# A change to a kernel

A Trainium2 kernel in raw Bass. Each change is traced through the code before it is run; then its result is given, and at the end why.

## The inputs

From the reference program:

~~~python
D_MODEL = 1024
BATCH = 1
SEQ = 256
DEPTH = 1
HEAD_DIM = 64
MOBA_HEADS = 8
FOX_HEADS = 8
A_WIDTH = MOBA_HEADS * HEAD_DIM
B_WIDTH = FOX_HEADS * HEAD_DIM
ROPE_DIM = HEAD_DIM // 4
ROPE_THETA = 500000.0
MOBA_BLOCK = 256
MOBA_TOPK = 3
MOBA_Q_CHUNK = 64
Q_BLOCK = 128
FORGET_BIAS_CENTER = 3.0
PEER_HEADS = 8
PEER_NKEYS = 128
PEER_NEXPERTS = PEER_NKEYS * PEER_NKEYS
PEER_KEY_DIM = 256
PEER_HALF = PEER_KEY_DIM // 2
PEER_TOPK = 16
PEER_TOKEN_CHUNK = 128
IN_COLS = 3 * A_WIDTH + 3 * B_WIDTH + FOX_HEADS + 2 * D_MODEL
RMS_EPS = 1e-6
DEPTH_2 = 2
CHUNK = 64
N_META = 16
N_A = DEPTH_2 // 2
N_B = DEPTH_2 - N_A
D_FF = 2816
POOL_WINDOWS = (2, 4, 8, 16)
N_POOL_GROUPS = len(POOL_WINDOWS)
POOL_GROUP = D_MODEL // N_POOL_GROUPS
N_HEADS = 8
QK_NOPE = 64
QK_ROPE = 32
V_HEAD = 64
KV_RANK = 256
Q_RANK = 384
ROPE_THETA_2 = 10000.0
EPS = 1e-6
_drawn_inputs = setup_inputs
def setup_inputs(seed=0):
    out = dict(first_inputs(seed))
    for name, value in second_inputs(seed + 1).items():
        if name != "x":
            out[name + "_2"] = value
    return out
def setup_inputs(seed=0):
    import zlib
    import numpy as np
    out = dict(_drawn_inputs(seed))
    spreads = {}
    factors = {'norm_mix_g': 2.83,
     'kv_in_norm_2': 3.988,
     'kv_latent_norm_2': 4.242,
     'q_latent_norm_2': 5.737}
    for name, (base, spread) in spreads.items():
        noise = np.random.default_rng([zlib.crc32(name.encode()), seed]).standard_normal(out[name].shape)
        drawn = base * np.exp(spread * noise) if base else spread * noise
        out[name] = __import__('jax').numpy.asarray(drawn.astype(out[name].dtype))
    for name, factor in factors.items():
        out[name] = (out[name] * factor).astype(out[name].dtype)
    return out
~~~

## The kernel

This version passes the check below. Parts that the changes do not touch are left out, as marked.

~~~python
import numpy as np
import concourse.bass as bass
from concourse import mybir
from contextlib import ExitStack
P = 128
D = 1024
KT = D // P
SEQ = 256
TT = SEQ // P
HD = 64
HEADS = 8
NH1 = 2 * HEADS
# ... lines 13 to 17 left out
L = META + SEQ
DFF = 2816
FT = DFF // P
FFNS = 4
PIECE = FT // 2 * P
# ... lines 23 to 29 left out
SLOT = 2304
RING = 4
BANKS = 4
# ... lines 33 to 89 left out
QKV_CHUNKS = 12
CHUNK, ATILE, VTILE, AFULL, VFULL = (first_of(c) for c in range(1, 6))
G_MIX, G_FIN1, G_FFN1, G_MIX2, G_FFN2, G_KVIN, G_OUT, G_PSC, G_KVL, G_QL, G_ALL = (
# ... lines 93 to 96 left out
def build(nc, a):
# ... lines 98 to 103 left out
    with ctx:
        def sb(name, shape, dt=f32, stack=ctx):
            return stack.enter_context(nc.sbuf_tensor(name, shape, dt))
        def sem(name):
            return ctx.enter_context(nc.semaphore(name))
        tables = sb("tables", [P, C_ALL])
        gains = sb("gains", [P, G_ALL])
# ... lines 111 to 120 left out
        ring = sb("ring", [P, RING, SLOT])
# ... lines 122 to 124 left out
        meta = sb("meta", [META, D])
# ... lines 126 to 129 left out
        h_tok = sb("h_tok", [P, TT, D], stack=one)
        xn_tok = sb("xn_tok", [P, TT, D], stack=one)
        turned = ExitStack()
        gain_ffn = sb("gain_ffn", [P, D], stack=turned)
# ... lines 134 to 137 left out
        onehot_j = sb("onehot_j", [P, 2, HALF_J, GROUP], bf16, stack=one)
        onehot_i = sb("onehot_i", [P, 2, KEYS, GROUP], bf16, stack=one)
        iota8 = sb("iota8", [P, KEYS, GROUP], bf16, stack=one)
# ... lines 141 to 153 stand in the diff
        split = ExitStack()
        mix_hi = sb("mix_hi", [P, KT, SEQ], f32r, stack=split)
        mix_lo = sb("mix_lo", [P, KT, SEQ], f32r, stack=split)
        split.close()
        untransposed = ExitStack()
        y_tok = sb("y_tok", [P, TT, D], stack=untransposed)
# ... lines 160 to 199 left out
        coef = sb("coef", [P, 2 * SEQ], stack=peer)
        coef_hi = sb("coef_hi", [P, 2, 2 * SEQ], f32r, stack=peer)
        coef_lo = sb("coef_lo", [P, 2, 2 * SEQ], f32r, stack=peer)
# ... lines 203 to 208 stand in the diff
        wide = ExitStack()
# ... lines 210 to 216 stand in the diff
        ckv = sb("ckv", [P, 2, L], stack=att)
        ckn = sb("ckn", [P, 2, L], stack=att)
        krope = sb("krope", [P, 3, ROPE2], stack=att)
# ... lines 220 to 241 left out
        abank = [ctx.enter_context(nc.psum_tensor(f"act_bank{i}", [P, 512], f32)) for i in range(BANKS)]
        vbank = [ctx.enter_context(nc.psum_tensor(f"dve_bank{i}", [P, 512], f32)) for i in range(BANKS)]
# ... lines 244 to 246 left out
        chunk_full = [sem(f"chunk_full{i}") for i in range(RING)]
        chunk_done = sem("chunk_done")
        hi_made = sem("hi_made")
        lo_made = sem("lo_made")
        hidden_hi_made = sem("hidden_hi_made")
        hidden_ready = sem("hidden_ready")
        act_full = sem("act_full")
        dve_full = sem("dve_full")
        act_emptied = sem("act_emptied")
        dve_emptied = sem("dve_emptied")
# ... lines 257 to 276 left out
        h_stored = [sem(f"h_stored{i}") for i in range(RING)]
        h_full = [sem(f"h_full{i}") for i in range(RING)]
# ... lines 279 to 283 left out
        coef_made = sem("coef_made")
        coef_hi_made = sem("coef_hi_made")
        coef_lo_made = sem("coef_lo_made")
# ... lines 287 to 292 stand in the diff
        krope_copied = sem("krope_copied")
        krope_ready = sem("krope_ready")
        qrope_ready = sem("qrope_ready")
# ... lines 296 to 301 left out
        def _(sp):
            sp.dma_start(h_tok[:, :, :], a["x"].rearrange("(t p) n -> p t n", p=P)).then_inc(x_loaded, 16)
            sp.dma_start(tables[:, :], a["tables"]).then_inc(small_loaded, 16)
            sp.dma_start(gains[:, :], a["gains"]).then_inc(small_loaded, 16)
# ... lines 306 to 309 left out
            def load(chunk, more, src):
                slot = chunk % RING
                if chunk >= RING:
                    sp.wait_ge(chunk_done, chunk + more - RING + 1)
                sp.dma_start(ring[:, slot, 0:src.shape[-1]], src).then_inc(chunk_full[slot], 16)
            def stream(stage, src, n, skip=0):
                c0 = CHUNK[stage] + skip
# ... lines 317 to 335 left out
            def store_h(i, j):
                sp.wait_ge(act_emptied, 4 * i + (ATILE["peer_h"] + j + 1))
                sp.dma_start(of_experts(a["h_scratch"], i, j), hbuf[:, j, :]).then_inc(h_stored[j], 16)
            c0 = CHUNK["peer_h"]
# ... lines 340 to 345 left out
            c0 = CHUNK["peer_v"]
# ... lines 347 to 375 left out
        def _(pool):
            def split_lo(c, nth, i):
                for m in range(EXPERTS_C):
                    w = slice(m * D, (m + 1) * D)
                    pool.wait_ge(half_hi_made, 8 * i + (2 * nth + m + 1))
                    nc.gpsimd.tensor_tensor(w_lo[:, c % 2, w], ring[:, c % RING, w], w_hi[:, c % 2, w].bitcast(f32),
                                            ALU.subtract).then_inc(half_lo_made, 1)
            for stage, n in (("gates", 8), ("peer_q", 8), ("peer_h", EC)):
                with pool.Fori(0, n // 4) as i:
                    for j in range(4):
                        split_lo(CHUNK[stage] + j, SPLIT[stage] + j, i)
            pool.wait_ge(pickT_ready, 1)
            for half in range(2):
                with pool.Fori(0, GROUPS // 4) as i:
                    for j in range(4):
                        pool.wait_ge(matched_j, 4 * i + (GROUPS * half + j + 1))
                        toks = bass.ds(4 * GROUP * i + GROUP * j, GROUP)
                        nc.gpsimd.tensor_tensor(
                            gated[:, j % 2, 2, :, :], onehot_j[:, j % 2, :, :],
                            gateT[:, 2, toks].unsqueeze(1).to_broadcast([P, HALF_J, GROUP]), ALU.mult).then_inc(gated_j, 1)
# ... lines 396 to 401 stand in the diff
            def a_tile(n, more=0):
                if n >= BANKS:
                    pe.wait_ge(act_emptied, n + more - BANKS + 1)
                return abank[n % BANKS]
            def v_tile(n, more=0):
                if n >= BANKS:
                    pe.wait_ge(dve_emptied, n + more - BANKS + 1)
                return vbank[n % BANKS]
            def arrived(c, turns=0):
                pe.wait_ge(chunk_full[c % RING], 16 * (c // RING + 1) + 16 * turns)
                return ring[:, c % RING, :]
# ... lines 413 to 423 left out
            pe.wait_ge(dve_emptied, VTILE["mix_T"] + 4)
# ... lines 425 to 435 left out
            def qkv_chunk(j, i):
                c = CHUNK["qkv"] + j
                pe.wait_ge(lo_made, 4 * i + (j + 1))
# ... lines 439 to 445 left out
            def by_halves(stage, j, i, hi, lo, more=0):
                c = CHUNK[stage] + j
                for m in range(2):
                    pe.wait_ge(half_lo_made, 8 * i + (2 * (SPLIT[stage] + j) + m + 1))
# ... lines 450 to 468 left out
            pe.wait_ge(act_emptied, ATILE["forget"])
# ... lines 470 to 477 left out
            def qk(h, n, n_turned):
# ... lines 479 to 483 left out
                for t in range(TT):
                    seen = (t + 1) * P
# ... lines 486 to 542 left out
            pe.wait_ge(act_emptied, ATILE["scores"])
# ... lines 544 to 591 left out
            with pe.Fori(0, HALF_C // 4 - 1) as i:
# ... lines 593 to 595 left out
            with pe.Fori(0, HALF_C // 4 - 1) as i:
# ... lines 597 to 601 left out
            turn_tokens(lambda t, k: xn_tok[:, t, k * P:(k + 1) * P], VTILE["embed_T"], None)
            bank = v_tile(VTILE["embed_T"] + 4)
# ... lines 604 to 606 left out
            last.then_inc(dve_full, 1)
            def norm_mean(stage, seen):
                pe.wait_ge(sq_seen, seen)
# ... lines 610 to 638 stand in the diff
                        bank = v_tile(nv + j, 4 * i)
# ... lines 640 to 652 stand in the diff
                g = d // 2
                if d % 2 == 0:
                    pe.wait_ge(pooled_ready, g + 1)
                bank = v_tile(VTILE["pool"] + d)
                for k in range(2):
# ... lines 658 to 668 stand in the diff
                for k in range(KT):
                    last = mm(bank[:, 0:L], w[:, k, c * P:(c + 1) * P], un[:, k, :], start=(k == 0), stop=(k == KT - 1))
                last.then_inc(dve_full, 1)
# ... lines 672 to 679 left out
            mm(a_tile(ATILE["kv_norm"])[:, 0:L], mean_kv[:, :], latsum[:, :], start=True, stop=True).then_inc(act_full, 1)
# ... lines 681 to 691 left out
                last.then_inc(act_full, 1)
            for t, (t0, nt) in enumerate(TOKS2):
                bank = a_tile(ATILE["ukv"] + HEADS + t)
# ... lines 695 to 704 stand in the diff
                bank = v_tile(VTILE["dq"] + c)
                for k in range(KT):
                    last = mm(bank[:, 0:L], w[:, k, (c % 2) * P:(c % 2 + 1) * P], un[:, k, :],
# ... lines 708 to 710 left out
            mm(a_tile(ATILE["q_norm"])[:, 0:L], mean_q[:, :], latsum[:, :], start=True, stop=True).then_inc(act_full, 1)
# ... lines 712 to 721 left out
            pe.wait_ge(act_emptied, ATILE["mla"])
# ... lines 723 to 728 left out
            def qk2(h, n, n_turned):
                pe.wait_ge(dve_emptied, n_turned + 1)
                bank, col = v_tile(n), 0
                for t, (t0, nt) in enumerate(TOKS2):
                    seen = t0 + nt
# ... lines 734 to 749 left out
            def weigh_values2(h, n, n_turned):
                pe.wait_ge(act_emptied, n_turned + 2)
# ... lines 752 to 773 left out
            pe.wait_ge(dve_emptied, VTILE["o_T"])
# ... lines 775 to 779 left out
            pe.wait_ge(dve_emptied, VTILE["w_o"])
            for d in range(KT):
                w = arrived(CHUNK["w_o"] + d // 4)[:, 0:2048].rearrange("p (k n) -> p k n", k=4)
                bank = v_tile(VTILE["w_o"] + d)
# ... lines 784 to 793 stand in the diff
            def token_norm(turn):
                for t in range(TT):
                    nc.scalar.activation(xn_tok[:, t, :], h_tok[:, t, :], ACT.Square,
                                         accum_out=sumsq[:, 2 * turn + t:2 * turn + t + 1]).then_inc(sumsq_ready, 1)
                act.wait_ge(sumsq_ready, 2 * (turn + 1))
                nc.scalar.activation(rms_tok[:, 2 * turn:2 * turn + 2], sumsq[:, 2 * turn:2 * turn + 2], ACT.Sqrt,
                                     bias=eps[:, 0:1], scale=1.0 / D).then_inc(rms_ready, 1)
            def split_hi(c, width, more=0):
                act.wait_ge(chunk_full[c % RING], 16 * (c // RING + 1) + 4 * more)
                if c >= 2:
                    act.wait_ge(chunk_done, more + (c - 1))
                nc.scalar.activation(w_hi[:, c % 2, 0:width], ring[:, c % RING, 0:width], ACT.Copy).then_inc(hi_made, 1)
            def split_halves(stage, j, i=0):
                c, nth = CHUNK[stage] + j, SPLIT[stage] + j
                act.wait_ge(chunk_full[c % RING], 16 * (c // RING + 1) + 16 * i)
                for m in range(2):
                    if m == 1 or (stage != "peer_v" and j < 2):
# ... lines 811 to 813 left out
                    w = slice(m * D, (m + 1) * D)
                    nc.scalar.activation(w_hi[:, c % 2, w], ring[:, c % RING, w], ACT.Copy).then_inc(half_hi_made, 1)
# ... lines 816 to 819 left out
            def empty_chunk(stage, j, i, func, out):
                act.wait_ge(chunk_done, 4 * i + (CHUNK[stage] + j + 1))
                nc.scalar.activation(out, abank[(ATILE[stage] + j) % BANKS][:, :].rearrange("p (t n) -> p t n", t=2), func)\
                    .then_inc(act_emptied, 1)
# ... lines 824 to 837 left out
            nc.scalar.activation(zf[:, 0, :], abank[ATILE["forget"] % BANKS][0:HEADS, 0:SEQ], ACT.Identity,
                                 bias=b_forget[:, 0:1]).then_inc(act_emptied, 1)
            act.wait_ge(act_emptied, ATILE["forget"] + 1)
            nc.scalar.activation(zf[:, 1, :], zf[:, 0, :], ACT.Abs).then_inc(forget_step, 1)
            act.wait_ge(forget_step, 1)
            nc.scalar.activation(zf[:, 2, :], zf[:, 1, :], ACT.Exp, scale=-1.0).then_inc(forget_step, 1)
# ... lines 844 to 849 left out
            def exps(h):
                act.wait_ge(negmax_ready, h + 1)
                for t in range(TT):
                    seen = (t + 1) * P
# ... lines 854 to 856 left out
            def empty_probs(h):
# ... lines 858 to 860 left out
                nc.scalar.activation(probT1[:, h % 2, :, :].rearrange("p g n -> p (g n)"),
                                     abank[(ATILE["attend"] + h) % BANKS][:, 0:3 * P], ACT.Copy).then_inc(act_emptied, 1)
# ... lines 863 to 867 left out
            act.wait_ge(dve_emptied, VTILE["peer_T"])
# ... lines 869 to 874 left out
            for n in range(8):
# ... lines 876 to 879 left out
                nc.scalar.activation(scores[:, n // 4, 512 * (n % 4):512 * (n % 4 + 1)],
                                     abank[(ATILE["scores"] + n) % BANKS][:, :], ACT.Copy).then_inc(act_emptied, 1)
            def gelu(j, i):
                act.wait_ge(chunk_done, 4 * i + (CHUNK["peer_h"] + j + 1))
                nc.scalar.activation(hbuf[:, j, :], abank[(ATILE["peer_h"] + j) % BANKS][:, :], ACT.Gelu)\
                    .then_inc(act_emptied, 1)
# ... lines 886 to 902 left out
            for half in range(2):
                with act.Fori(0, GROUPS // 4) as i:
                    for j in range(4):
                        act.wait_ge(act_full, 4 * i + (AFULL[f"gates{half}"] + j + 1))
                        nc.scalar.activation(
                            gate_m[:, :, bass.ds(4 * GROUP * i + GROUP * j, GROUP)].rearrange("p k t -> p t k"),
                            abank[(ATILE[f"gates{half}"] + j) % BANKS][:, :].rearrange("p (t k) -> p t k", t=GROUP),
                            ACT.Copy).then_inc(act_emptied, 1)
                def split_coef(nth, i):
# ... lines 912 to 914 left out
                    nc.scalar.activation(coef_hi[:, c % 2, :], coef[:, :], ACT.Copy).then_inc(coef_hi_made, 1)
                with act.Fori(0, HALF_C // 4 - half) as i:
# ... lines 917 to 923 left out
            split_hi(CHUNK["ffn0"], 2048)
            act.wait_ge(dve_emptied, VTILE["peer_v"] + 4)
            token_norm(2)
            def norm_rms(stage, which=0):
                act.wait_ge(act_full, AFULL[stage] + 1)
                nc.scalar.activation(rms[:, which, :], abank[ATILE[stage] % BANKS][:, 0:L], ACT.Sqrt,
                                     bias=eps[:, 0:1]).then_inc(act_emptied, 1)
# ... lines 931 to 964 stand in the diff
                    act.wait_ge(chunk_done, CHUNK["ukv"] + 1)
                else:
                    act.wait_ge(act_full, AFULL["ukv"] + n + 1)
                bank = abank[(ATILE["ukv"] + n) % BANKS]
                if n < HEADS:
                    out, src = KallT[0:QKN, n, :], bank[0:HD, 0:L]
                else:
# ... lines 972 to 978 stand in the diff
            for n in range(6):
                t, half = n // 2, n % 2
# ... lines 981 to 985 left out
                nc.scalar.activation(q_tok[0:nt, t, 4 * half:4 * half + 4, :].rearrange("p h n -> p (h n)"),
                                     abank[(ATILE["uq"] + n) % BANKS][0:nt, 0:384], ACT.Copy).then_inc(act_emptied, 1)
            def exps2(h):
                act.wait_ge(negmax_ready, NH1 + 2 * (h + 1))
                for t, (t0, nt) in enumerate(TOKS2):
                    nc.scalar.activation(prob2[0:nt, h % 2, t, 0:t0 + nt], score2[0:nt, h % 2, t, 0:t0 + nt], ACT.Exp,
                                         bias=stat2[0:nt, 1, h, t:t + 1], scale=QHD ** -0.5,
                                         accum_out=stat2[0:nt, 2, h, t:t + 1]).then_inc(exp_done, 1)
            def empty_probs2(h):
# ... lines 995 to 998 left out
                nc.scalar.activation(probT2m[:, h % 2, :], abank[(ATILE["mla"] + n) % BANKS][0:META, 0:L],
                                     ACT.Copy).then_inc(act_emptied, 1)
                act.wait_ge(act_full, AFULL["mla"] + n + 2)
                nc.scalar.activation(probT2[:, h % 2, :, :].rearrange("p g n -> p (g n)"),
                                     abank[(ATILE["mla"] + n + 1) % BANKS][:, 0:3 * P], ACT.Copy).then_inc(act_emptied, 1)
            for i in range(HEADS + 1):
                if i < HEADS:
                    exps2(i)
# ... lines 1007 to 1012 stand in the diff
        @block.vector
        def _(dve):
            v = nc.vector
            steps = [0]
            def then(ins):
                steps[0] += 1
                ins.then_inc(dstep, 1)
                dve.wait_ge(dstep, steps[0])
            v.memset(ones[:, :], 1.0).then_inc(consts_set, 1)
            v.memset(mean_d[:, :], 1.0 / D).then_inc(consts_set, 1)
# ... lines 1023 to 1025 left out
            def token_norm(turn, gain=None):
                dve.wait_ge(rms_ready, turn + 1)
                then(v.reciprocal(rstd_tok[:, 2 * turn:2 * turn + 2], rms_tok[:, 2 * turn:2 * turn + 2]))
                for t in range(TT):
                    s = rstd_tok[:, 2 * turn + t:2 * turn + t + 1]
                    if gain is None:
                        v.tensor_scalar(xn_tok[:, t, :], h_tok[:, t, :], s, None, ALU.mult).then_inc(xn_ready, 1)
                    else:
                        v.scalar_tensor_tensor(xn_tok[:, t, :], h_tok[:, t, :], s, gain, ALU.mult, ALU.mult)\
                            .then_inc(xn_ready, 1)
            def empty_turned(stage, out_of, gain=None):
                for n in range(4):
                    t, half = n // 2, n % 2
                    dve.wait_ge(dve_full, VFULL[stage] + n + 1)
                    src = vbank[(VTILE[stage] + n) % BANKS][:, :].rearrange("p (k n) -> p k n", k=4)
                    out = out_of(t, half)
                    if gain is None:
                        v.tensor_copy(out, src).then_inc(dve_emptied, 1)
                    else:
                        g = gains[:, gain + 4 * half:gain + 4 * half + 4].unsqueeze(2).to_broadcast([P, 4, P])
                        v.tensor_tensor(out, src, g, ALU.mult).then_inc(dve_emptied, 1)
            def split_lo(c, made, width, more=0):
                dve.wait_ge(hi_made, more + (made + 1))
                v.tensor_tensor(w_lo[:, c % 2, 0:width], ring[:, c % RING, 0:width], w_hi[:, c % 2, 0:width].bitcast(f32),
                                ALU.subtract).then_inc(lo_made, 1)
            def split_xn(stage, hi, lo):
                dve.wait_ge(dve_emptied, VTILE[stage] + 4)
                then(v.tensor_copy(hi[:, :, :], xnT[:, :, :]))
                v.tensor_tensor(lo[:, :, :], xnT[:, :, :], hi[:, :, :].bitcast(f32), ALU.subtract).then_inc(xn_split, 1)
# ... lines 1055 to 1064 left out
            def rotate(x1, x2, cos, sin, tmp, ready):
                for m, (x, w) in enumerate([(x1, cos), (x2, sin), (x1, sin), (x2, cos)]):
                    ins = v.tensor_tensor(tmp(m), x, w, ALU.mult)
                    if m < 3:
                        steps[0] += 1
                        ins.then_inc(dstep, 1)
# ... lines 1071 to 1073 left out
            dve.wait_ge(act_emptied, ATILE["forget"])
# ... lines 1075 to 1083 left out
            v.tensor_scalar(csum[:, 2, :], csum[:, 1, :], float(HD) ** 0.5, None, ALU.mult).then_inc(decay_ready, 1)
            dve.wait_ge(decay_ready, 1)
            def decay_rows(h):
                for m, sign in enumerate((1.0, -1.0)):
                    v.tensor_scalar(chead[:, h % 2, m, :], csum[:, 2, :], ident[0:HEADS, h - HEADS:h - HEADS + 1], sign,
                                    ALU.mult, ALU.mult).then_inc(chead_ready, 1)
            def softmax_top(h, n, nf):
# ... lines 1091 to 1093 left out
                for t in range(TT):
                    seen = (t + 1) * P
                    ins = v.tensor_tensor_reduce(
# ... lines 1097 to 1159 left out
            for t in range(TT):
# ... lines 1161 to 1175 left out
                for s in range(2):
# ... lines 1177 to 1179 left out
                    for h in range(HEADS):
                        ins = v.tensor_tensor(m4[:, h], m4[:, h],
                                              keys[:, h, s, :].unsqueeze(1).to_broadcast([P, TOPK, TOPK]), ALU.mult)
                        steps[0] += 1
                        ins.then_inc(dstep, 1)
# ... lines 1185 to 1188 left out
                v.tensor_tensor(sums, sums, gate_s[:, t, 0, :].unsqueeze(2).to_broadcast([P, HEADS, TOPK]),
                                ALU.subtract).then_inc(gate_shifted, 1)
            for t in range(TT):
# ... lines 1192 to 1194 left out
                v.tensor_tensor(gate_e[:, t, :, :], gate_e[:, t, :, :],
                                gate_s[:, t, 1, :].unsqueeze(2).to_broadcast([P, HEADS, TOPK]),
                                ALU.mult).then_inc(picks_ready, 1)
# ... lines 1198 to 1200 left out
            for t in range(TT):
                bank = vbank[(VTILE["pick_T"] + t) % BANKS]
                then(v.tensor_copy(pickT[:, :, tok1(t)], bank[:, 0:2 * P].rearrange("p (q n) -> p q n", q=2)))
                v.tensor_copy(coef[:, tok1(t)], bank[:, 2 * P:3 * P]).then_inc(dve_emptied, 1)
            dve.wait_ge(dve_emptied, VTILE["pick_T"] + 2)
# ... lines 1206 to 1211 left out
            for half in range(2):
                with dve.Fori(0, GROUPS // 4) as i:
                    for j in range(4):
# ... lines 1215 to 1222 left out
                        for q in range(2):
                            ins = v.tensor_tensor(gated[:, j % 2, q, :, :], onehot_j[:, j % 2, :, :],
                                                  gateT[:, q, toks].unsqueeze(1).to_broadcast([P, HALF_J, GROUP]),
                                                  ALU.mult)
                        ins.then_inc(onehot_made, 1)
                dve.wait_ge(act_emptied, ATILE[f"gates{half}"] + GROUPS)
                with dve.Fori(0, HALF_C // 4) as i:
                    for j in range(4):
# ... lines 1231 to 1233 left out
                        v.tensor_tensor(coef[:, :], hbuf[:, j, :], pair, ALU.mult).then_inc(coef_made, 1)
                        dve.wait_ge(coef_hi_made, 4 * i + (nth + 1))
                        v.tensor_tensor(coef_lo[:, b, :], coef[:, :], coef_hi[:, b, :].bitcast(f32),
                                        ALU.subtract).then_inc(coef_lo_made, 1)
                        dve.wait_ge(coef_lo_made, 4 * i + (nth + 1))
            dve.wait_ge(chunk_done, CHUNK["peer_v"] + EC)
            for t in range(TT):
                for n in range(2):
                    x = h_tok[:, t, n * 512:(n + 1) * 512]
                    v.tensor_tensor(x, x, vbank[(VTILE["peer_v"] + 2 * t + n) % BANKS][:, :], ALU.add)\
                        .then_inc(dve_emptied, 1)
# ... lines 1245 to 1247 left out
            empty_turned("embed_T", lambda t, half: hT[:, 4 * half:4 * half + 4, META + t * P:META + (t + 1) * P], G_FIN1)
            dve.wait_ge(dve_full, VFULL["embed_T"] + 5)
            v.tensor_copy(hT[:, :, 0:META], vbank[(VTILE["embed_T"] + 4) % BANKS][:, 0:KT * META]
                          .rearrange("p (k n) -> p k n", k=KT)).then_inc(dve_emptied, 1)
# ... lines 1252 to 1273 stand in the diff
                dve.wait_ge(dve_emptied, more + (n + 1))
                dve.wait_ge(sq_seen, more + seen)
# ... lines 1276 to 1290 stand in the diff
                    else:
                        hi, lo = (m[:, bass.ds(more + f, 1), :].rearrange("p o t -> p (o t)") for m in (hid_hi, hid_lo))
                    v.tensor_copy(hi, x).then_inc(hidden_hi_made, 1)
                    dve.wait_ge(hidden_hi_made, more + (FT * n + f + 1))
                    v.tensor_tensor(lo, x, hi.bitcast(f32), ALU.subtract).then_inc(hidden_ready, 1)
# ... lines 1296 to 1323 stand in the diff
                src, ln, first = u, META + L, 1
                for s in range(g + 1):
                    shift = 1 << s
                    dst = win[:, s % 2, :, :]
                    then(v.tensor_tensor(dst[:, :, first:ln], src[:, :, first:ln], src[:, :, first - shift:ln - shift],
# ... lines 1329 to 1331 left out
                then(v.tensor_tensor(mean, mean, rcount[:, g, :].unsqueeze(1).to_broadcast([P, 2, L]), ALU.mult))
                v.tensor_tensor(poolT[:, 2 * g:2 * g + 2, :], mean, u[:, :, META:ln], ALU.subtract).then_inc(pooled_ready, 1)
                dve.wait_ge(pooled_ready, g + 1)
            for d in range(KT):
                if d == KT - 1:
                    dve.wait_ge(chunk_done, CHUNK["pool"] + 1)
                else:
# ... lines 1339 to 1348 stand in the diff
                for c in range(parts):
                    wait_tile(c)
                    v.tensor_copy(raw[:, c, :], vbank[(VTILE[stage] + c) % BANKS][:, 0:L]).then_inc(dve_emptied, 1)
                dve.wait_ge(dve_emptied, VTILE[stage] + parts)
                then(v.tensor_tensor(latsum[:, :], raw[:, 0, :], raw[:, 0, :], ALU.mult))
                for c in range(1, parts):
                    then(v.tensor_tensor(sq[:, :], raw[:, c, :], raw[:, c, :], ALU.mult))
                    ins = v.tensor_tensor(latsum[:, :], latsum[:, :], sq[:, :], ALU.add)
                    if c < parts - 1:
                        then(ins)
                ins.then_inc(latent_sq, 1)
                get_rstd(mean_stage, 1)
                for c in range(parts):
                    v.scalar_tensor_tensor(out[:, c, :], raw[:, c, :], gains[:, gain + c:gain + c + 1], rstd[:, 1, :],
                                           ALU.mult, ALU.mult).then_inc(latent_ready, 1)
            def rotate_keys():
                dve.wait_ge(krope_copied, 1)
                dve.wait_ge(act_emptied, ATILE["dkv"] + 1)
# ... lines 1367 to 1370 left out
                   lambda c: dve.wait_ge(dve_full, VFULL["dkv"] + c + 1))
            rotate_keys()
# ... lines 1373 to 1381 stand in the diff
                if c == 0:
                    dve.wait_ge(dve_full, VFULL["dq"] + 1)
# ... lines 1384 to 1386 left out
            dve.wait_ge(act_emptied, ATILE["mla"])
# ... lines 1388 to 1392 left out
            def both(op, ready, h, out, src, *rest):
                steps[0] += 1 if ready is dstep else 0
                op(stat2[0:META, out, h, 0:1], stat2[0:META, src, h, 0:1], *rest).then_inc(ready, 1)
                return op(stat2[:, out, h, 1:3], stat2[:, src, h, 1:3], *rest)
            def softmax_top2(h, n, nf):
# ... lines 1398 to 1401 left out
                for t, (t0, nt) in enumerate(TOKS2):
                    seen = t0 + nt
                    ins = v.tensor_tensor_reduce(
# ... lines 1405 to 1408 left out
                    if t < 2:
                        steps[0] += 1
                        ins.then_inc(dstep, 1)
                ins.then_inc(dve_emptied, 1)
                dve.wait_ge(dstep, steps[0])
                dve.wait_ge(dve_emptied, n + 1)
                both(v.tensor_scalar, negmax_ready, h, 1, 0, -QHD ** -0.5, None, ALU.mult).then_inc(negmax_ready, 1)
            def attended2(h, n, nf):
# ... lines 1417 to 1419 left out
                for t, (t0, nt) in enumerate(TOKS2):
                    ins = v.tensor_scalar(o_tok[0:nt, t, h * HD:(h + 1) * HD], vbank[n % BANKS][0:nt, t * HD:(t + 1) * HD],
# ... lines 1422 to 1424 left out
                    ins.then_inc((dstep, y_ready, dve_emptied)[t], 1)
            n, nf = VTILE["mla"], VFULL["mla"]
            for i in range(HEADS + 3):
                if i < HEADS:
                    dve.wait_ge(dve_full, nf + 1)
                    v.tensor_copy(qT[:, i % 2, :], vbank[n % BANKS][0:QHD, 0:L]).then_inc(dve_emptied, 1)
# ... lines 1431 to 1437 left out
            for k in range(4):
                dve.wait_ge(dve_full, VFULL["o_T"] + k + 1)
                v.tensor_copy(oT[:, k, :], vbank[(VTILE["o_T"] + k) % BANKS][:, 0:L]).then_inc(dve_emptied, 1)
            then(v.memset(sqsum[:, :], 0.0))
            for d in range(KT):
                if d % 4 == 3:
                    dve.wait_ge(chunk_done, CHUNK["w_o"] + d // 4 + 1)
                else:
# ... lines 1446 to 1455 stand in the diff
                t, half = n // 2, n % 2
                dve.wait_ge(dve_full, VFULL["out_T"] + n + 1)
                v.tensor_copy(out_tok[:, t, 512 * half:512 * (half + 1)], vbank[(VTILE["out_T"] + n) % BANKS][:, :])\
                    .then_inc(out_ready, 1)
INPUTS = [
    ("x", (SEQ, D)), ("tables", (P, C_ALL)), ("gains", (P, G_ALL)), ("w_forget", (P, KT, HEADS)),
    ("b_forget", (HEADS, 1)), ("gain_ffn", (P, D)), ("meta", (META, D)),
    ("w_qkv", (12, P, 2048)), ("w_gates", (8, P, 2048)), ("w_branch", (4, P, 2048)), ("w_out", (4, P, 2048)),
    ("w_peer", (8, P, 2048)), ("keysT", (P, 2048)), ("expert_u", (EC, P, 2048)), ("expert_v", (EC, P, 2048)),
    ("w_gu", (FFNS * FT, P, 2048)), ("w_down", (FFNS * 2 * KT, P, PIECE)), ("w_pool", (P, 2048)),
    ("w_dkv", (P, 2304)), ("w_ukv", (P, 2048)), ("w_dq_a", (P, 2048)), ("w_dq_b", (P, 1024)), ("w_uq", (P, 2304)),
    ("w_o", (2, P, 2048)),
# ... lines 1468 to 1476 left out
    for q, (t0, nt) in enumerate(TOKS2):
# ... lines 1478 to 1485 left out
    for q, (t0, nt) in enumerate(TOKS2):
# ... lines 1487 to 1496 left out
def col_chunks(w, width=256):
# ... lines 1498 to 1516 left out
    for n, (which, layer) in enumerate(order):
# ... lines 1518 to 1557 left out
~~~

## The check

Each version is built for the chip and then run in the instruction-level simulator with its race detector on. The run must end, and the outputs must be finite and agree with the reference within bounds. A version can fail by a data race, a semaphore race, a deadlock, NaN or inf, wrong values, a read of memory that it has not written, or a refusal by the build. The simulator fills memory that was never written with NaN and refuses most reads of bytes that still belong to an earlier tile.

## Change 1, to the kernel above

~~~diff
--- before.py
+++ after.py
@@ -141,13 +141,12 @@
         one.close()
         un_hi = sb("un_hi", [P, KT, L], f32r)
         un_lo = sb("un_lo", [P, KT, L], f32r)
-        un_tmp = sb("un_tmp", [P, 2, L])
+        un_tmp = sb("un_tmp", [P, 4, L])
         sqsum = sb("sqsum", [P, L])
         sq = sb("sq", [P, L])
         rms = sb("rms", [P, 2, L])
         rstd = sb("rstd", [P, 2, L])
-        latsum = sb("latsum", [P, L])
-        sb("rest_of_block_one", [P, (3 * TT + 1) * D - (2 * KT + 9) * L])
+        sb("rest_of_block_one", [P, (3 * TT + 1) * D - (2 * KT + 10) * L])
         w_hi = sb("w_hi", [P, 2, 2048], f32r)
         w_lo = sb("w_lo", [P, 2, 2048], f32r)
         mixer = ExitStack()
@@ -203,6 +202,7 @@
         peer.close()
         mean_kv = sb("mean_kv", [P, P])
         mean_q = sb("mean_q", [P, P])
+        latsum = sb("latsum", [P, L])
         hT = sb("hT", [P, KT, L])
         KallT = sb("KallT", [QHD, HEADS, L])
         v_tok = sb("v_tok", [P, 3, HEADS * HD])
@@ -210,7 +210,7 @@
         hid_hi = sb("hid_hi", [P, FT, L], f32r, stack=wide)
         hid_lo = sb("hid_lo", [P, FT, L], f32r, stack=wide)
         hid_tmp = sb("hid_tmp", [P, 2, L], stack=wide)
-        silu_g = sb("silu_g", [P, 4, L], stack=wide)
+        gate_g = sb("gate_g", [P, 4, L], stack=wide)
         wide.close()
         un = sb("un", [P, KT, L])
         att = ExitStack()
@@ -287,6 +287,14 @@
         sq_seen = sem("sq_seen")
         sq_made = sem("sq_made")
         un_ready = sem("un_ready")
+        first_lo_made = sem("first_lo_made")
+        gained = sem("gained")
+        gained_hi = sem("gained_hi")
+        gained_split = sem("gained_split")
+        rstd_ready = sem("rstd_ready")
+        gate_scaled = sem("gate_scaled")
+        silu_made = sem("silu_made")
+        gate_ready = sem("gate_ready")
         pooled_ready = sem("pooled_ready")
         latent_sq = sem("latent_sq")
         latent_ready = sem("latent_ready")
@@ -396,6 +404,51 @@
                 with pool.Fori(0, HALF_C // 4) as i:
                     for j in range(4):
                         split_lo(CHUNK["peer_v"] + j, SPLIT["peer_v"] + HALF_C * half + j, i)
+            def h_times_gain(n, gain, final, ahead):
+                def times(k):
+                    pool.wait_ge(dve_emptied, final(k))
+                    if k >= 4:
+                        pool.wait_ge(gained_split, KT * n + k - 3)
+                    nc.gpsimd.tensor_scalar(un_tmp[:, k % 4, :], hT[:, k, :], gains[:, gain + k:gain + k + 1], None,
+                                            ALU.mult).then_inc(gained, 1)
+                for k in range(ahead):
+                    times(k)
+                for k in range(KT):
+                    if k + ahead < KT:
+                        times(k + ahead)
+                    pool.wait_ge(gained_hi, KT * n + k + 1)
+                    nc.gpsimd.tensor_tensor(un_lo[:, k, :], un_tmp[:, k % 4, :], un_hi[:, k, :].bitcast(f32), ALU.subtract)\
+                        .then_inc(gained_split, 1)
+            def first_lo(n):
+                c = CHUNK[f"ffn{n}"]
+                pool.wait_ge(hi_made, QKV_CHUNKS + (FT + 2 * KT) * n + 1)
+                nc.gpsimd.tensor_tensor(w_lo[:, c % 2, :], ring[:, c % RING, 0:2048], w_hi[:, c % 2, :].bitcast(f32),
+                                        ALU.subtract).then_inc(first_lo_made, 1)
+            def scale_gates(n, norms):
+                pool.wait_ge(rstd_ready, norms)
+                def scale(f, more):
+                    g = gate_g[:, (VTILE[f"ffn{n}"] + f) % 4, :]
+                    pool.wait_ge(act_emptied, more + (ATILE[f"ffn{n}"] + f + 1))
+                    nc.gpsimd.tensor_tensor(g, g, rstd[:, 0, :], ALU.mult).then_inc(gate_scaled, 1)
+                    pool.wait_ge(silu_made, more + (FT * n + f + 1))
+                    nc.gpsimd.tensor_tensor(g, g, rstd[:, 0, :], ALU.mult).then_inc(gate_ready, 1)
+                with pool.Fori(0, FT // 4) as i:
+                    for j in range(4):
+                        scale(j, 4 * i)
+                for f in range(FT // 4 * 4, FT):
+                    scale(f, 0)
+            first_lo(0)
+            h_times_gain(0, G_FFN1, lambda k: VTILE["embed_T"] + 5, 2)
+            scale_gates(0, 1)
+            first_lo(1)
+            h_times_gain(1, G_FFN2, lambda k: VTILE["pool"] + k + 1, 1)
+            scale_gates(1, 3)
+            h_times_gain(2, G_FFN1 + KT, lambda k: VTILE["ffn1"] + FT + KT, 2)
+            first_lo(2)
+            scale_gates(2, 4)
+            first_lo(3)
+            h_times_gain(3, G_FFN2 + KT, lambda k: VTILE["w_o"] + k + 1, 1)
+            scale_gates(3, 6)
         @block.tensor
         def _(pe):
             mm = nc.tensor.matmul
@@ -610,29 +663,34 @@
                 mm(a_tile(ATILE[stage])[:, 0:L], mean_d[:, :], sqsum[:, :], start=True, stop=True).then_inc(act_full, 1)
             def three_passes(out, c, col, hi, lo, first, last):
                 return passes(out, w_hi[:, c % 2, col:col + P], w_lo[:, c % 2, col:col + P], hi, lo, first, last)
-            def gate_up(c, f, na, nv, more, un_seen):
-                pe.wait_ge(lo_made, more + (f + 1))
+            def gate_up(c, f, na, nv, more, first_of_ffn):
+                if first_of_ffn is None:
+                    pe.wait_ge(lo_made, more + (f + 1))
+                else:
+                    pe.wait_ge(first_lo_made, first_of_ffn + 1)
                 bank = v_tile(nv, more)
                 for k in range(KT):
-                    if un_seen is not None:
-                        pe.wait_ge(un_ready, un_seen + k + 1)
+                    if first_of_ffn is not None:
+                        pe.wait_ge(gained_split, KT * first_of_ffn + k + 1)
                     three_passes(bank[:, 0:L], c, (KT + k) * P, un_hi[:, k, :], un_lo[:, k, :], k == 0, k == KT - 1)
                 bank = a_tile(na, more)
                 for k in range(KT):
                     last = three_passes(bank[:, 0:L], c, k * P, un_hi[:, k, :], un_lo[:, k, :], k == 0, k == KT - 1)
                 last.then_inc(chunk_done, 1)
-            def ffn(n, un_seen):
+            def ffn(n, norm=None, seen=None):
                 stage = f"ffn{n}"
                 c0, na, nv = CHUNK[stage], ATILE[stage], VTILE[stage]
-                split = QKV_CHUNKS + (FT + 2 * KT) * n
+                split = QKV_CHUNKS + (FT + 2 * KT - 1) * n - 1
                 for f in range(4):
-                    gate_up(c0 + f, split + f, na + f, nv + f, 0, un_seen if f == 0 else None)
+                    gate_up(c0 + f, split + f, na + f, nv + f, 0, n if f == 0 else None)
+                    if f == 0 and norm:
+                        norm_mean(norm, seen)
                 with pe.Fori(1, FT // 4) as i:
                     for j in range(4):
                         gate_up(c0 + j, split + j, na + j, nv + j, 4 * i, None)
                 for f in range(FT // 4 * 4, FT):
                     gate_up(c0 + f, split + f, na + f, nv + f, 0, None)
-                pe.wait_ge(hidden_ready, FT * (n + 1))
+                pe.wait_ge(hidden_ready, FT * n + FT // 2)
                 c0, split, nv = c0 + FT, split + FT, nv + FT
                 with pe.Fori(0, 2) as i:
                     for j in range(4):
@@ -640,13 +698,14 @@
                         for half in range(2):
                             c = 2 * j + half
                             pe.wait_ge(lo_made, 8 * i + (split + c + 1))
+                            if c == 1:
+                                pe.wait_ge(hidden_ready, FT * (n + 1))
                             for m in range(FT // 2):
                                 f = half * (FT // 2) + m
                                 last = three_passes(bank[:, 0:L], c0 + c, m * P, hid_hi[:, f, :], hid_lo[:, f, :],
                                                     f == 0, f == FT - 1)
                             last.then_inc(chunk_done, 1)
-            norm_mean("norm0", 1)
-            ffn(0, 0)
+            ffn(0, "norm0", 1)
             norm_mean("norm1", 9)
             w = arrived(CHUNK["pool"])[:, 0:2048].rearrange("p (g k n) -> p g k n", g=4, k=2)
             for d in range(KT):
@@ -658,11 +717,10 @@
                     last = mm(bank[:, 0:L], w[:, g, k, (d % 2) * P:(d % 2 + 1) * P], poolT[:, 2 * g + k, :],
                               start=(k == 0), stop=(k == 1))
                 last.then_inc(chunk_done if d == KT - 1 else dve_full, 1)
-            norm_mean("norm2", 17)
-            ffn(1, 16)
+            ffn(1, "norm2", 17)
             norm_mean("norm3", 25)
             for k in range(KT):
-                pe.wait_ge(un_ready, 24 + k + 1)
+                pe.wait_ge(un_ready, 8 + k + 1)
             w = arrived(CHUNK["dkv"])[:, 0:2304].rearrange("p (k n) -> p k n", k=KT)
             for c in range(2):
                 bank = v_tile(VTILE["dkv"] + c)
@@ -695,10 +753,10 @@
                 for k in range(2):
                     last = mm(bank[0:nt, :], ckn[:, k, t0:t0 + nt], w[:, 1, k, :], start=(k == 0), stop=(k == 1))
                 last.then_inc(chunk_done if t == 2 else act_full, 1)
-            ffn(2, 32)
+            ffn(2)
             norm_mean("norm4", 33)
             for k in range(KT):
-                pe.wait_ge(un_ready, 40 + k + 1)
+                pe.wait_ge(un_ready, 16 + k + 1)
             for c in range(3):
                 slot = arrived(CHUNK["dq"] + c // 2)
                 w = (slot[:, 0:2048] if c < 2 else slot[:, 0:1024]).rearrange("p (k n) -> p k n", k=KT)
@@ -784,10 +842,9 @@
                 for k in range(4):
                     last = mm(bank[:, 0:L], w[:, k, (d % 4) * P:(d % 4 + 1) * P], oT[:, k, :], start=(k == 0), stop=(k == 3))
                 last.then_inc(chunk_done if d % 4 == 3 else dve_full, 1)
-            norm_mean("norm5", 41)
-            ffn(3, 48)
+            ffn(3, "norm5", 41)
             norm_mean("norm6", 49)
-            pe.wait_ge(un_ready, 64)
+            pe.wait_ge(un_ready, 32)
             turn_tokens(lambda t, k: un[:, k, META + t * P:META + (t + 1) * P], VTILE["out_T"], None)
         @block.scalar
         def _(act):
@@ -931,34 +988,45 @@
             def ffn(n):
                 stage = f"ffn{n}"
                 c0 = CHUNK[stage]
-                def silu(f, more):
+                def hi_and_silu(f, more, width):
+                    g = gate_g[:, (VTILE[stage] + f) % 4, :]
                     act.wait_ge(chunk_done, more + (c0 + f + 1))
-                    nc.scalar.activation(silu_g[:, (VTILE[stage] + f) % 4, :],
-                                         abank[(ATILE[stage] + f) % BANKS][:, 0:L], ACT.Silu).then_inc(act_emptied, 1)
+                    nc.scalar.activation(g, abank[(ATILE[stage] + f) % BANKS][:, 0:L], ACT.Copy).then_inc(act_emptied, 1)
+                    split_hi(c0 + f + 2, width, more)
+                    act.wait_ge(gate_scaled, more + (FT * n + f + 1))
+                    nc.scalar.activation(g, g, ACT.Silu).then_inc(silu_made, 1)
                 with act.Fori(0, FT // 4) as i:
                     for j in range(4):
-                        split_hi(c0 + j + 1, 2048, 4 * i)
-                        silu(j, 4 * i)
+                        hi_and_silu(j, 4 * i, 2048)
                 for f in range(FT // 4 * 4, FT):
-                    split_hi(c0 + f + 1, 2048 if f < FT - 1 else PIECE)
-                    silu(f, 0)
+                    hi_and_silu(f, 0, PIECE)
                 with act.Fori(0, 3) as i:
                     for j in range(4):
-                        split_hi(c0 + FT + 1 + j, PIECE, 4 * i)
-                for c in range(12, 2 * KT - 1):
-                    split_hi(c0 + FT + 1 + c, PIECE)
+                        split_hi(c0 + FT + 2 + j, PIECE, 4 * i)
+                for c in range(14, 2 * KT):
+                    split_hi(c0 + FT + c, PIECE)
+            def gained_hi_parts(n):
+                for k in range(KT):
+                    act.wait_ge(gained, KT * n + k + 1)
+                    nc.scalar.activation(un_hi[:, k, :], un_tmp[:, k % 4, :], ACT.Copy).then_inc(gained_hi, 1)
+            gained_hi_parts(0)
+            split_hi(CHUNK["ffn0"] + 1, 2048)
             norm_rms("norm0")
             ffn(0)
             norm_rms("norm1")
             split_hi(CHUNK["ffn1"], 2048)
+            gained_hi_parts(1)
+            split_hi(CHUNK["ffn1"] + 1, 2048)
             norm_rms("norm2")
             ffn(1)
             norm_rms("norm3")
+            gained_hi_parts(2)
             act.wait_ge(chunk_done, CHUNK["dkv"] + 1)
             bank = abank[ATILE["dkv"] % BANKS]
             nc.scalar.activation(krope[:, 1:3, :], bank[:, ROPE2:3 * ROPE2].rearrange("p (t n) -> p t n", t=2),
                                  ACT.Copy).then_inc(krope_copied, 1)
             nc.scalar.activation(krope[0:META, 0, :], bank[0:META, 0:ROPE2], ACT.Copy).then_inc(act_emptied, 1)
+            split_hi(CHUNK["ffn2"], 2048)
             norm_rms("kv_norm", 1)
             for n in range(11):
                 if n == 10:
@@ -972,7 +1040,7 @@
                     nt = TOKS2[n - HEADS][1]
                     out, src = v_tok[0:nt, n - HEADS, :], bank[0:nt, :]
                 nc.scalar.activation(out, src, ACT.Copy).then_inc(act_emptied, 1)
-            split_hi(CHUNK["ffn2"], 2048)
+            split_hi(CHUNK["ffn2"] + 1, 2048)
             ffn(2)
             norm_rms("norm4")
             norm_rms("q_norm", 1)
@@ -1007,6 +1075,8 @@
                 if i >= 1:
                     empty_probs2(i - 1)
             split_hi(CHUNK["ffn3"], 2048)
+            gained_hi_parts(3)
+            split_hi(CHUNK["ffn3"] + 1, 2048)
             norm_rms("norm5")
             ffn(3)
             norm_rms("norm6")
@@ -1252,22 +1322,20 @@
             dve.wait_ge(dve_emptied, VTILE["embed_T"] + 5)
             then(v.tensor_tensor(un[:, :, :], hT[:, :, :], hT[:, :, :], ALU.mult))
             v.tensor_reduce(sqsum[:, :], un[:, :, :].rearrange("p k t -> p t k"), AX, ALU.add).then_inc(sq_seen, 1)
+            norms = [0]
             def get_rstd(stage, which=0):
                 dve.wait_ge(act_emptied, ATILE[stage] + 1)
-                then(v.reciprocal(rstd[:, which, :], rms[:, which, :]))
+                ins = v.reciprocal(rstd[:, which, :], rms[:, which, :])
+                if which:
+                    then(ins)
+                else:
+                    norms[0] += 1
+                    ins.then_inc(rstd_ready, 1)
+                    dve.wait_ge(rstd_ready, norms[0])
             def normed(gain, out=un, at=0):
                 for k in range(KT):
                     v.scalar_tensor_tensor(out[:, k, at:at + L], hT[:, k, :], gains[:, gain + k:gain + k + 1], rstd[:, 0, :],
                                            ALU.mult, ALU.mult).then_inc(un_ready, 1)
-            UN = {G_FFN1: 0, G_FFN2: 16, G_FFN1 + KT: 32, G_FFN2 + KT: 48}
-            def normed_split(gain):
-                for k in range(KT):
-                    x = un_tmp[:, k % 2, :]
-                    then(v.scalar_tensor_tensor(x, hT[:, k, :], gains[:, gain + k:gain + k + 1], rstd[:, 0, :],
-                                                ALU.mult, ALU.mult))
-                    then(v.tensor_copy(un_hi[:, k, :], x))
-                    v.tensor_tensor(un_lo[:, k, :], x, un_hi[:, k, :].bitcast(f32), ALU.subtract).then_inc(un_ready, 1)
-                    dve.wait_ge(un_ready, UN[gain] + k + 1)
             def add_and_square(d, src, scale, n, more, seen):
                 h = hT[:, d, :] if isinstance(d, int) else hT[:, bass.ds(d, 1), :].rearrange("p o t -> p (o t)")
                 v.scalar_tensor_tensor(h, src, scale, h, ALU.mult, ALU.add).then_inc(dve_emptied, 1)
@@ -1276,15 +1344,18 @@
                 v.tensor_tensor(sq[:, :], h, h, ALU.mult).then_inc(sq_made, 1)
                 dve.wait_ge(sq_made, more + seen)
                 v.tensor_tensor(sqsum[:, :], sqsum[:, :], sq[:, :], ALU.add).then_inc(sq_seen, 1)
-            def ffn(n, seen):
+            def ffn(n, norm, seen):
                 stage = f"ffn{n}"
                 c0, split = CHUNK[stage], QKV_CHUNKS + (FT + 2 * KT) * n
+                split_lo(c0 + 1, split + 1, 2048)
+                if norm:
+                    get_rstd(norm)
                 then(v.memset(sqsum[:, :], 0.0))
                 def gate(f, more):
-                    dve.wait_ge(act_emptied, more + (ATILE[stage] + f + 1))
+                    dve.wait_ge(gate_ready, more + (FT * n + f + 1))
                     nt = VTILE[stage] + f
                     x = hid_tmp[:, f % 2, :]
-                    v.tensor_tensor(x, silu_g[:, nt % 4, :], vbank[nt % BANKS][:, 0:L], ALU.mult).then_inc(dve_emptied, 1)
+                    v.tensor_tensor(x, gate_g[:, nt % 4, :], vbank[nt % BANKS][:, 0:L], ALU.mult).then_inc(dve_emptied, 1)
                     dve.wait_ge(dve_emptied, more + (nt + 1))
                     if isinstance(more, int):
                         hi, lo = hid_hi[:, f, :], hid_lo[:, f, :]
@@ -1296,28 +1367,25 @@
                     dve.wait_ge(hidden_ready, more + (FT * n + f + 1))
                 with dve.Fori(0, FT // 4) as i:
                     for j in range(4):
-                        split_lo(c0 + j + 1, split + j + 1, 2048, 4 * i)
+                        split_lo(c0 + j + 2, split + j + 2, 2048, 4 * i)
                         gate(j, 4 * i)
                 for f in range(FT // 4 * 4, FT):
-                    split_lo(c0 + f + 1, split + f + 1, 2048 if f < FT - 1 else PIECE)
+                    split_lo(c0 + f + 2, split + f + 2, PIECE)
                     gate(f, 0)
                 c0, split = c0 + FT, split + FT
                 nt = VTILE[stage] + FT
                 for c in range(2 * KT):
-                    if c < 2 * KT - 1:
-                        split_lo(c0 + c + 1, split + c + 1, PIECE)
                     if c % 2:
                         d = c // 2
                         dve.wait_ge(chunk_done, c0 + c + 1)
                         add_and_square(d, vbank[(nt + d) % BANKS][:, 0:L], 0.5, nt + d, 0, seen + d)
-            split_lo(CHUNK["ffn0"], QKV_CHUNKS, 2048)
-            get_rstd("norm0")
-            normed_split(G_FFN1)
-            ffn(0, 1)
+                    if c < 2 * KT - 2:
+                        split_lo(c0 + c + 2, split + c + 2, PIECE)
+            ffn(0, "norm0", 1)
             get_rstd("norm1")
             then(v.memset(padded[:, :, 0:META], 0.0))
             normed(G_MIX2, padded, META)
-            dve.wait_ge(un_ready, 16)
+            dve.wait_ge(un_ready, 8)
             then(v.memset(sqsum[:, :], 0.0))
             for g in range(4):
                 u = padded[:, 2 * g:2 * g + 2, :]
@@ -1339,10 +1407,7 @@
                     dve.wait_ge(dve_full, VFULL["pool"] + d + 1)
                 nt = VTILE["pool"] + d
                 add_and_square(d, vbank[nt % BANKS][:, 0:L], gains[:, G_PSC + d:G_PSC + d + 1], nt, 0, 9 + d)
-            split_lo(CHUNK["ffn1"], QKV_CHUNKS + FT + 2 * KT, 2048)
-            get_rstd("norm2")
-            normed_split(G_FFN2)
-            ffn(1, 17)
+            ffn(1, "norm2", 17)
             get_rstd("norm3")
             normed(G_KVIN)
             def latent(stage, parts, mean_stage, raw, out, gain, wait_tile):
@@ -1373,9 +1438,7 @@
             dve.wait_ge(dve_full, VFULL["k_rope"] + 1)
             v.tensor_copy(KallT[QKN:QHD, :, :], vbank[VTILE["k_rope"] % BANKS][0:ROPE2, 0:L].unsqueeze(1)
                           .to_broadcast([ROPE2, HEADS, L])).then_inc(dve_emptied, 1)
-            split_lo(CHUNK["ffn2"], QKV_CHUNKS + 2 * (FT + 2 * KT), 2048)
-            normed_split(G_FFN1 + KT)
-            ffn(2, 25)
+            ffn(2, None, 25)
             get_rstd("norm4")
             normed(G_MIX2 + KT)
             def dq_tile(c):
@@ -1446,10 +1509,7 @@
                     dve.wait_ge(dve_full, VFULL["w_o"] + d // 4 * 3 + d % 4 + 1)
                 nt = VTILE["w_o"] + d
                 add_and_square(d, vbank[nt % BANKS][:, 0:L], 1.0, nt, 0, 33 + d)
-            split_lo(CHUNK["ffn3"], QKV_CHUNKS + 3 * (FT + 2 * KT), 2048)
-            get_rstd("norm5")
-            normed_split(G_FFN2 + KT)
-            ffn(3, 41)
+            ffn(3, "norm5", 41)
             get_rstd("norm6")
             normed(G_OUT)
             for n in range(4):
~~~

### Trace

1. Hunks in order.
- SBUF: `un_tmp` goes from 2L to 4L, `latsum` leaves block one for the place after `mean_q`, and the filler uses `(2 * KT + 10) * L`. `silu_g` becomes `gate_g`.
- Eight semaphores are added.
- Pool gains `h_times_gain`, `first_lo` and `scale_gates`, four times each.
- PE: `gate_up` f=0 waits on `first_lo_made` and `gained_split`. `norm_mean` follows f=0. The lo_made base, hidden_ready and un_ready waits change.
- ACT: `hi_and_silu` splits two chunks ahead. `gained_hi_parts` is new and some `split_hi` calls move.
- DVE: `normed_split` and the first split are removed. `get_rstd` counts rstd_ready, `gate` waits on gate_ready, and the splits run two ahead.

2. Space. Block one holds un_hi 8L + un_lo 8L + un_tmp 4L + sqsum L + sq L + rms 2L + rstd 2L = 26L = (2*8+10)L. The filler keeps w_hi at its old address. `latsum` adds 272*4 = 1088 bytes later on. The total cannot be formed because buffers are left out.

3. Algebra. un is now h*gain without rstd, so gate and up products both lack one rstd. Pool gives silu(g*rstd)*rstd, and DVE multiplies by the raw up bank. The result is silu(g*rstd)*(up*rstd), as before. `rstd[:, 0, :]` is per token, so it commutes with the contraction over features.

4. hi_made. Per ffn, ACT makes c0, c0+1, then f=0..21 makes c0+2..c0+23, the loop of 12 makes c0+24..c0+35, and c=14,15 make c0+36,37. That is 38 = FT+2KT. Widths: f=19 makes c0+21 (2048, the last gate chunk); f=20,21 make down chunks with PIECE. `first_lo` waits for 12+38n+1, which is c0, and DVE's first split waits for 12+38n+2, which is c0+1. All agree.

5. lo_made. DVE now makes 37 per ffn, c0 being Pool's. PE waits for `split + f + 1` = 12+37n+f. f=1 needs one of this ffn, f=21 needs 21. Down c=0 waits for 12+37n+22, and chunk c0+22 is the 22nd. At i=1, c=7 it needs 12+37n+37, the last. The counts close.

6. Could `w_hi` or `w_lo` be overwritten early? split_hi(c) waits for chunk_done c-1, meaning c-2 is finished. For ffn2 the split of c0 comes after `act.wait_ge(chunk_done, CHUNK["dkv"] + 1)`, and ukv at c0-1 uses the ring directly. Pool's lo write and DVE's both follow hi_made, so they inherit this order. Pool's ring read precedes first_lo_made, on which PE waits before chunk_done frees the slot.

7. un_tmp. With ahead=2, k=2 calls times(4), which waits for gained_split 8n+1: lo(0) is complete, and it followed gained_hi 8n+1. times(7) at k=5 waits for 8n+4, lo(3). With ahead=1 the waits are the same. For the Pool-to-Pool hazard that the Trainium skill's GPSIMD page warns of, the lo subtraction reads what Pool wrote, but behind gained, ACT and gained_hi, all semaphore waits. Across ffns, the dve_emptied wait follows PE's wait on all eight gained_split.

8. un_hi and un_lo between ffns. ffn1's times(0) waits for dve_emptied pool+1, after every ffn0 matmul. ffn2's waits for `VTILE["ffn1"] + FT + KT`, the last down tile, whose chunk_done follows all gate_up reads. For n=0 the old h_tok and xn_tok bytes are covered by embed_T+5, after all five transposed tiles. Each `final(k)` names the increment on the write of `hT[:, k, :]` itself.

9. Does Pool's hT read meet a DVE write? The next hT writes are the ffn's down additions, after PE consumed gained_split. The read is ordered.

10. Tile order. PE writes ffn tile na = N+1 before norm tile N. a_tile(N+1) needs act_emptied N-2 and a_tile(N) needs N-3; both are met by older tiles. ACT empties N first, on act_full, then na on chunk_done. PE f=3 needs act_emptied N+1, the norm, already issued after f=0. Banks N%4 and (N+1)%4 differ, so no deadlock and no bank conflict appears.

11. Startup cycle? DVE does split_lo(c0+1), needing ACT's split_hi(c0+1), placed after gained_hi_parts and before norm_rms. gained needs only Pool and the previous stage's DVE. split_hi(c0+1) needs chunk_done c0, the previous stage's last chunk. For ffn3, Pool's first_lo(3) comes before h_times_gain(3), and ACT's split_hi(ffn3) before gained_hi_parts(3). For ffn2 both orders are reversed on both engines. No cycle.

12. Steady state. At f: ACT copies g, splits f+2 (chunk_done c0+f+1, just met), waits gate_scaled; Pool waits act_emptied, scales, waits silu_made, scales again; DVE splits f+2, then waits gate_ready 22n+f+1. PE f+1 needs lo of f+1, made one DVE turn earlier. This flows. In the down phase DVE at c=0 makes chunk 2, at c=1 adds tile 0 then makes chunk 3; of the splits, PE's chunk 1 needs only the one made at f=21.

13. gate_g reuse. ACT's copy for f+4 waits for PE's f+4, whose v_tile needs dve_emptied nv+f+1, increments on the DVE read of slot f. The in-place steps alternate on act_emptied, gate_scaled, silu_made and gate_ready. A shared slot is therefore always handed over.

14. `gate_g` aliases buffers opened after `wide.close()`. Formerly PE's f=0 waited for DVE's normed_split. In ffn2, could ACT write while DVE still uses ckv or krope? PE's kv and k_rope work precedes ffn2 and consumes latent and rotation outputs, which DVE finishes before the k_rope tile; its last copy touches only vbank and KallT. The lines with PE's latent_ready and krope_ready waits are left out, but they are unchanged. In ffn1, pooled_ready precedes; in ffn3, PE's oT products do.

15. rstd and sqsum. rstd_ready reaches 1 at norm0, 3 at norm2, 4 at norm3, 6 at norm5, matching `scale_gates(n, 1/3/4/6)`. The next reciprocal on slot 0 comes after DVE has waited for all 22 gate_ready. memset of sqsum follows get_rstd, whose act_emptied follows the norm matmul; for ffn2 the norm3 call does this.

16. hidden_ready. Chunk 0 reads f=0..10 and waits for 22n+11; c==1 waits for 22(n+1). DVE then writes only hid 20 and 21. un_ready is now 8, 16, 24, 32; PE waits for 8+k+1, 16+k+1 and 32. These match.

17. Operands. Pool touches only SBUF: un_tmp, un_hi, un_lo, hT, gains, gate_g, rstd, ring, w_hi, w_lo. A subtraction with f32r output on Pool already exists. tensor_scalar takes a [P,1] fp32 scalar. Nothing breaks a stated rule.

18. No fault is found. The riskiest new access is ACT's write to `gate_g` in ffn2 with DVE's old un_ready gate gone; it closes on PE's order behind `last.then_inc(chunk_done if t == 2 else act_full, 1)` in ukv and `act.wait_ge(chunk_done, more + (c0 + f + 1))`. Residual doubt lies in the unseen space total and the omitted waits. The forecast is a pass.

Verdict before the run: it passes the check (chance of passing: 83 in 100).

### Result

The version passed the check.

## Why change 1 passed

A near version failed with a semaphore race:

~~~text
SemaphoreRace: DVE (I-11596) increments semaphore 108:lo_made from 89 to 90 and is not ordered after PE (I-6017)'s wait for it >= 89, which can be met by Pool (I-1456) (incremented it to 89) and also by this update: on hardware the wait may pass after either.
~~~

From that version to this one:

~~~diff
--- before.py
+++ after.py
@@ -288,4 +288,5 @@
         sq_made = sem("sq_made")
         un_ready = sem("un_ready")
+        first_lo_made = sem("first_lo_made")
         gained = sem("gained")
         gained_hi = sem("gained_hi")
@@ -423,5 +424,5 @@
                 pool.wait_ge(hi_made, QKV_CHUNKS + (FT + 2 * KT) * n + 1)
                 nc.gpsimd.tensor_tensor(w_lo[:, c % 2, :], ring[:, c % RING, 0:2048], w_hi[:, c % 2, :].bitcast(f32),
-                                        ALU.subtract).then_inc(lo_made, 1)
+                                        ALU.subtract).then_inc(first_lo_made, 1)
             def scale_gates(n, norms):
                 pool.wait_ge(rstd_ready, norms)
@@ -663,10 +664,13 @@
             def three_passes(out, c, col, hi, lo, first, last):
                 return passes(out, w_hi[:, c % 2, col:col + P], w_lo[:, c % 2, col:col + P], hi, lo, first, last)
-            def gate_up(c, f, na, nv, more, gained_before):
-                pe.wait_ge(lo_made, more + (f + 1))
+            def gate_up(c, f, na, nv, more, first_of_ffn):
+                if first_of_ffn is None:
+                    pe.wait_ge(lo_made, more + (f + 1))
+                else:
+                    pe.wait_ge(first_lo_made, first_of_ffn + 1)
                 bank = v_tile(nv, more)
                 for k in range(KT):
-                    if gained_before is not None:
-                        pe.wait_ge(gained_split, gained_before + k + 1)
+                    if first_of_ffn is not None:
+                        pe.wait_ge(gained_split, KT * first_of_ffn + k + 1)
                     three_passes(bank[:, 0:L], c, (KT + k) * P, un_hi[:, k, :], un_lo[:, k, :], k == 0, k == KT - 1)
                 bank = a_tile(na, more)
@@ -677,7 +681,7 @@
                 stage = f"ffn{n}"
                 c0, na, nv = CHUNK[stage], ATILE[stage], VTILE[stage]
-                split = QKV_CHUNKS + (FT + 2 * KT) * n
+                split = QKV_CHUNKS + (FT + 2 * KT - 1) * n - 1
                 for f in range(4):
-                    gate_up(c0 + f, split + f, na + f, nv + f, 0, KT * n if f == 0 else None)
+                    gate_up(c0 + f, split + f, na + f, nv + f, 0, n if f == 0 else None)
                     if f == 0 and norm:
                         norm_mean(norm, seen)
~~~

The tightest place is chunk c0 of ffn2, whose low part Pool makes while DVE makes c0+1. In the near version both incremented `lo_made`. There c0 is count 12 + 38*2 + 1 = 89, the value in the message, and DVE's `split_lo(c0 + 1, ...)` is the 89 to 90 update. That split waits only on `hi_made`, which ACT supplies without waiting for `first_lo(2)`. DVE's increment could therefore be the 89th, letting PE read a `w_lo` half that Pool had not written.

The other ffns are likely ordered by position. `first_lo(0)`, `first_lo(1)` and `first_lo(3)` stand before `h_times_gain`, and ACT's `split_hi` of c0+1 follows `gained_hi_parts`, which needs it. For n=2, `h_times_gain(2, ...)` comes before `first_lo(2)`.

Here Pool's `first_lo` increments only `first_lo_made`, and PE waits for `first_of_ffn + 1`. The printed ffn splits that increment `lo_made` are DVE's, 37 per ffn, matched by `(FT + 2 * KT - 1) * n - 1`. The deciding rule comes from the message: a wait must not be reachable by another engine's increment that is ordered neither after the wait nor after the increments it counts. The simulator pass settles nothing about the chip.

The trace in hindsight. The forecast was right. Step 5 decided most of it: it gave DVE 37 increments and found PE's waits at 12+37n+f and 12+37n+37, and a recount agrees. It recounted values only and never asked whether two engines could meet one wait, which is the risk the near version shows. Step 18 named ACT's `gate_g` write as riskiest instead. Step 8's last sentence is false as worded: only ffn1 and ffn3 have a `final(k)` that names the increment on the write of `hT[:, k, :]`. For ffn0 and ffn2 it is one constant, the increment of the last write to `hT`, which is later and so still safe. Step 11's "only Pool and the previous stage's DVE" is too narrow: from k=2 on with ahead=1, or k=3 on with ahead=2, `gained` also needs ACT's earlier `gained_hi`, on which Pool waits in between, which closes no cycle. Step 14 named the wrong buffers: in the printed order `gate_g` starts 46L into `wide`, while `ckv`, `ckn` and `krope` follow `un` from 8L on, over `hid_hi`, so none of them lies under `gate_g`. Its ordering argument does not depend on that. Step 14 also rested on left-out `latent_ready` and `krope_ready` waits, and step 2 left the space total open; the result settles both for the simulator and build.

To carry over. When part of a counted series of splits moves to another engine, check for each wait whether the other engine's next increment can arrive first, in every instance of the stage; a differently ordered one such as ffn2 may be the only one exposed.
